# Transformer-like block: parallel sequence mixers, convolutional gated feed-forward, gated embedding, norms

A Trainium2 kernel in Tile, and a series of changes to it. Each change is traced through the code, then its result is given.

The first part walks four chunks of 512 tokens through the norm, the mixers and the output projection, and writes the residual to `x1d`. The second part takes the chunks in pairs: `load_p` and `pe_products` write embedding products to `ppd`, `h2_kb` prepares operands in 28 `hx` slots, and 22 calls of `up` per pair write to `actd`; `down`, `gates` and `fin` then finish all chunks. Weights stream through `w_load` into three `wr` slots and are split into high and low parts, of which the `wh` tag has four slots. `nc.tensor` runs in code order throughout, and `nc.sync` does so in the second part. Slots of each tag pass from one tile to the next when all accesses of the earlier tile are done.

## The inputs

The reference program's inputs, by name, type and shape:

~~~text
x: float32 [1, 2048, 1024]
p: float32 [1, 1, 2048, 256]
norm1_g: float32 [1, 1024]
w_in: float32 [1, 1024, 2304]
a_ln_g: float32 [1, 256]
a_ln_b: float32 [1, 256]
a_ws: float32 [1, 4, 128, 128]
a_bs: float32 [1, 4, 128]
b_conv_w: float32 [1, 4, 256]
b_conv_b: float32 [1, 256]
b_wa: float32 [1, 4, 64, 64]
b_ba: float32 [1, 256]
b_wx: float32 [1, 4, 64, 64]
b_bx: float32 [1, 256]
b_lam: float32 [1, 256]
c_lb: float32 [1, 256]
c_norm_g: float32 [1, 64]
d_w: float32 [1, 4, 64, 64]
d_scale: float32 [1, 256]
w_out: float32 [1, 1024, 1024]
norm2_g: float32 [1, 1024]
w_up: float32 [1, 1024, 5632]
ffn_conv_w: float32 [1, 3, 5632]
ffn_conv_b: float32 [1, 5632]
w_down: float32 [1, 2816, 1024]
norm3_g: float32 [1, 1024]
w_pe: float32 [1, 256, 1024]
w_pg: float32 [1, 1024, 1024]
final_g: float32 [1024]
~~~

## The kernel

This version passes the check below. Parts that the changes do not touch are left out, as marked.

~~~python
import itertools
from contextlib import ExitStack
from types import SimpleNamespace
import numpy as np
import concourse.bass as bass
import concourse.tile as tile
from concourse import mybir
from concourse.masks import make_identity
from concourse._compat import with_exitstack
F32 = mybir.dt.float32
F32R = mybir.dt.float32r
BF16 = mybir.dt.bfloat16
U8 = mybir.dt.uint8
AF = mybir.ActivationFunctionType
ALU = mybir.AluOpType
PSUM = bass.MemoryType.PSUM
P = 128
D = 1024
KD = 8
C = 512
NT = 4
FF = 2816
NJ = FF // P
EPS = 1e-6
ZCOL = dict(f0=1280, f1=1408, q0=1024, q1=1152, xb0=512, xb1=640, d0=2048, d1=2176,
            gb0=768, gb1=896, g0=1792, g1=1920, u0=0, u1=128)
ZB = list(ZCOL)
W_Z = {n: i for i, n in enumerate(ZB)}
W_IV = 14
W_OUT = W_IV + 4
W_UP = W_OUT + 8
W_DN = W_UP + 2 * NJ
W_PG = W_DN + NJ
W_PE = W_PG + 8
W_ALL = W_PE + 2
CN = {}
# ... lines 37 to 41 left out
NCOL = _n
NK = NJ // 2
AB11, AB12, AB22, AB21, AT2, AT1 = range(6)
DOWN = ("P1", "P6", "P7", "P5", "P3", "P4", "P2", "P2")
@with_exitstack
def trunk(ctx: ExitStack, tc: tile.TileContext, x, pT, wpk, cols, bd, wsT, bsr, masks, invd, out):
    nc = tc.nc
    V, S, G, T = nc.vector, nc.scalar, nc.gpsimd, nc.tensor
    NCH = x.shape[0]
    cst = ctx.enter_context(tc.tile_pool(name="cst", bufs=1))
    wp = ctx.enter_context(tc.tile_pool(name="wp", bufs=2))
    sm = ctx.enter_context(tc.tile_pool(name="sm", bufs=2))
    pm = ctx.enter_context(tc.tile_pool(name="pm", bufs=2, space=PSUM))
    pa = ctx.enter_context(tc.tile_pool(name="pa", bufs=4, space=PSUM))
    px = ctx.enter_context(tc.tile_pool(name="px", bufs=2, space=PSUM))
    x1d = tc.dram_tile([NCH, P, KD, C], F32, name="x1d")
    actd = tc.dram_tile([NK, P, 6, NCH // 2, C], F32, name="actd")
    ppd = tc.dram_tile([NCH, KD, P, C], F32, name="ppd")
    col = cst.tile([P, NCOL], F32, tag="col", name="col")
    ident = cst.tile([P, P], F32, tag="ident", name="ident")
    make_identity(nc, ident)
    mhalf = cst.tile([P, 16], F32, tag="mhalf", name="mhalf")
    G.memset(mhalf, -0.5)
    ones = cst.tile([P, P], F32, tag="ones", name="ones")
    V.memset(ones, 1.0)
    onesr = cst.tile([P, P], F32R, tag="onesr", name="onesr")
    V.tensor_copy(onesr, ones)
    def cc(name, i=0, n=1):
        return col[:, CN[name] + i:CN[name] + i + n]
    ctx.enter_context(tc.manual_schedule(engines={nc.tensor.engine}))
    order = []
    for c in range(NCH):
        order += [W_Z[n] for n in ("f0", "f1", "q0", "q1")] + [W_IV + i for i in range(4)]
        order += [W_Z[n] for n in ("xb0", "xb1", "d0")]
        order += [W_Z[n] for n in (("d1", "gb0") if c else ("gb0", "d1"))]
        order += [W_Z[n] for n in ("gb1", "g0", "g1", "u0", "u1")]
        order += [W_OUT + hf * 4 + kp for hf in range(2) for kp in (3, 1, 2, 0)]
    for pr in range(NCH // 2):
        order += [W_PE, W_PE + 1] + [("u", j + e * NK) for j in range(NK) for e in range(2)]
    order += [(p, kk) for p in DOWN for kk in range(NK)]
    for c in range(NCH):
        order += [W_PG + hf * 4 + kp for hf in range(2) for kp in range(4)]
    order = order[:-4]
    wq, wr, hks, NX = [], [], [], []
    wpos = [0, 0, 0]
    def w_new():
        return wp.tile([P, D], F32, tag="wr", name="wr", bufs=3)
    def w_raw(i, parts=1):
        raw = w_new()
        w = D // parts
        for n in range(parts):
            nc.sync.dma_start(raw[:, n * w:(n + 1) * w], wpk[i, :, n * w:(n + 1) * w])
        return raw
    def w_part(*src):
        raw = w_new()
        for n, (i, h) in enumerate(src):
            nc.sync.dma_start(raw[:, n * C:(n + 1) * C], wpk[i, :, h * C:(h + 1) * C])
        return raw
    def d_load(p, kk):
        r0, r1 = W_DN + 2 * kk, W_DN + 2 * kk + 1
        return dict(P1=lambda: [w_part((r0, 1))], P2=lambda: [w_part((r0, 0))], P4=lambda: [w_part((r1, 1))],
                    P5=lambda: [w_raw(r1)], P7=lambda: [w_part((r0, 1), (r1, 0))],
                    P6=lambda: [w_raw(r1), w_part((r0, 1))], P3=lambda: [w_raw(r1), w_raw(r0)])[p]()
    def d_left(p, t):
        a, a2 = t[0][:, :C], t[0][:, C:]
# ... lines 107 to 120 left out
    def w_load(parts=1):
        e = order[wpos[0]]
        if isinstance(e, tuple):
            wr.append([w_raw(W_UP + 2 * e[1] + i) for i in range(2)] if e[0] == "u" else d_load(*e))
        else:
            wr.append(w_raw(e, parts))
        wpos[0] += 1
    def w_tile(dt=F32R, name="wh"):
        return wp.tile([P, D], dt, tag=name, name=name, bufs=4)
# ... lines 130 to 138 left out
    def w_up(g, v):
        H = D // 2
        a11, a12, a21, a22 = g[:, :H], g[:, H:], v[:, :H], v[:, H:]
        x1 = w_hl(g)
        sa = hks[1].tile([P, D], F32, tag="sw", name="sa", bufs=1)
# ... lines 144 to 149 left out
        hl = [hks[1].tile([P, H], F32R, tag=t, name=t, bufs=1) for t in ("w5h", "w5l")]
# ... lines 151 to 153 left out
        def part(x, i):
            return tuple(t[:, i * H:(i + 1) * H] for t in x)
        return dict(A11=part(x1, 0), A12=part(x1, 1), S2=part(x2, 0), S1=part(x2, 1), S4=part(x3, 0),
                    S3=part(x3, 1), A22=tuple(hl))
    def is_up(n):
        return n < len(order) and isinstance(order[n], tuple) and order[n][0] == "u"
# ... lines 160 to 170 left out
    def w_load_to(n):
        while wpos[0] < len(order) and wpos[0] < n:
            w_load()
    def w_ahead(eng=None):
        def ready():
# ... lines 176 to 179 left out
            return n < wpos[2] + (2 if u else 3) and (not u or len(hks) > 1)
        while ready():
            w_load_to(wpos[1] + 1)
            w_split(eng)
        n = wpos[1]
        w_load_to(n + (1 if is_up(n) else 2))
    def w_next(expect):
        w_ahead()
        return w_take(expect)
    def w_take(expect):
        wpos[2] += 1
        i, hi, lo = wq.pop(0)
        assert i == expect, (i, expect)
        return hi, lo
    def hkt(name):
        return hks[0].tile([P, C], F32R, tag="hk", name=name)
# ... lines 196 to 202 left out
    def block_k(ps, w, hT, k, terms=((1, 0), (0, 1), (0, 0))):
        ks = slice(k * P, (k + 1) * P)
        for i, (a, b) in enumerate(terms):
            T.matmul(ps, w[a][:, ks], hT[k][b], start=(k == 0 and i == 0), stop=(k == KD - 1 and i == 2))
    def block(wi, hT):
        wh, wl = w_next(wi)
        ps = pm.tile([P, C], F32, tag="mm", name="mm")
# ... lines 210 to 212 left out
    def moving(acc, wi, act, first, last, tokens=False, ts=slice(0, C)):
        mul4(acc, w_next(wi), act, first, last, tokens, ts)
# ... lines 215 to 231 left out
    def acc4(n=NT):
        return [pa.tile([P, C], F32, tag="acc", name="acc") for _ in range(n)]
    def acc2():
        return [pm.tile([P, C], F32, tag="mm", name="mm") for _ in range(2)]
    banks = itertools.cycle((0, 0, 0, 0, 1, 1, 0, 0, 0, 0, 1, 1))
    def acc6():
        return [(pm.tile([P, C], F32, tag="mm", name="mm") if next(banks) else
                 pa.tile([P, C], F32, tag="acc", name="acc")) for _ in range(4)]
    def acc8():
        return acc2() + acc4() + [px.tile([P, C], F32, tag="mx", name="mx") for _ in range(2)]
    def n_new(nsum, rb, tmp, diag, hl=None):
        t = nsum()
        return SimpleNamespace(sum=t, sums=[t], hl=hl, hls=None, rbt=rb, tmp=tmp, diag=diag, n=0, rtag="rs", late=False)
# ... lines 245 to 249 left out
            S.activation(sq, xb, AF.Square)
        if N.n:
            V.tensor_tensor(N.sum, N.sum, sq, op=ALU.add)
        N.n += 1
    def n_split(N, eng=None):
        N.hls = split(N.sum, "ns", eng, N.hl)
    def n_ss(N, whole=False, eng=None):
        nt = N.sums[0].shape[1] // P
        ps = px.tile([P, C], F32, tag="mx", name="mx")
        ms = sm.tile([P, nt], F32, tag="ms", name="ms")
        if N.hls:
            for i, t in enumerate(N.hls):
                T.matmul(ps, onesr, t, start=(i == 0), stop=(i == 1))
            dg = N.tmp().rearrange("p (a b) -> p a b", a=nt)
            V.tensor_tensor(dg, ps.rearrange("p (a b) -> p a b", a=nt),
                            ident.unsqueeze(1).broadcast_to([P, nt, P]), op=ALU.mult)
            V.tensor_reduce(ms, dg, axis=mybir.AxisListType.X, op=ALU.add)
            V.tensor_scalar(ms, ms, 1.0 / D, EPS, op0=ALU.mult, op1=ALU.add)
        else:
            for i in range(nt):
                for t in N.sums:
                    T.matmul(ps[:, i:i + 1], t[:, i * P:(i + 1) * P], ones[:, 0:1], start=(t is N.sums[0]),
                             stop=(t is N.sums[-1]))
            V.tensor_scalar(ms, ps[:, :nt], 1.0 / D, EPS, op0=ALU.mult, op1=ALU.add)
        N.r = sm.tile([P, nt], F32, tag=N.rtag, name="rs", bufs=NCH if N.rtag == "rx" else 2)
        G.tensor_tensor(N.r, ms, mhalf[:, :nt], op=ALU.pow)
        if not N.late:
            n_diag(N, whole, eng)
    def n_diag(N, whole=False, eng=None, tag="r"):
        r = N.r
        nt = r.shape[1]
        sh = [P, nt, P]
        def diag(t, e, dt):
            d = N.diag(dt)[:, :nt * P].rearrange("p (a b) -> p a b", a=nt)
            e.tensor_tensor(d, ident.unsqueeze(1).broadcast_to(sh), t.unsqueeze(2).broadcast_to(sh), op=ALU.mult)
            return d.rearrange("p a b -> p (a b)")
# ... lines 286 to 288 left out
        rh = sm.tile([P, nt], F32R, tag=tag + "h", name="rh")
        V.tensor_copy(rh, r)
        rl = sm.tile([P, nt], F32, tag=tag + "l", name="rl")
        V.tensor_tensor(rl, r, rh.bitcast(F32), op=ALU.subtract)
        N.d = [(onesr, diag(rh.bitcast(F32), V, F32R)), (onesr, diag(rl, eng or G, F32R))]
    def n_rb(N, psum=False):
        n = N.d[0][1].shape[1]
        ps = px.tile([P, C], F32, tag="mx", name="mx")[:, :n]
# ... lines 297 to 302 left out
    def rb_pair(pr, rbp, nd):
        for i in range(2):
            N = NX[2 * pr + i]
            N.diag = nd
            N.rbt = lambda i=i: rbp[:, i]
            n_diag(N, False, V, "rx")
            n_rb(N)
        return rbp
    def n_gain(N, xb, gname, k):
        a = N.tmp()
        V.scalar_tensor_tensor(a, xb, cc(gname, k), N.rb, op0=ALU.mult, op1=ALU.mult)
        return a
    def n_out(N, xb, gname, k, hkt=None, eng=None):
        return split(n_gain(N, xb, gname, k), "hT", eng, hkt)
    def gained(ps, g, name):
        hi = hkt(name + "h")
        S.activation(hi, ps, AF.Identity, scale=g)
        lo = hkt(name + "l")
        V.scalar_tensor_tensor(lo, ps, g, hi.bitcast(F32), op0=ALU.mult, op1=ALU.subtract)
        return hi, lo
    with ExitStack() as st:
        m1 = st.enter_context(tc.tile_pool(name="m1", bufs=1))
        c1 = st.enter_context(tc.tile_pool(name="c1", bufs=1))
        xp = st.enter_context(tc.tile_pool(name="xp", bufs=4))
        hk = st.enter_context(tc.tile_pool(name="hk", bufs=28))
        hks.append(hk)
        def load1(src, c):
            xs = []
            for i in range(4):
                t = xp.tile([P, 2, C], F32, tag="x", name="x")
                nc.sync.dma_start(t, src[c, :, 2 * i:2 * i + 2])
                xs += [t[:, 0], t[:, 1]]
            return xs
        xs0 = []
        for k in range(KD):
            if k % 2 == 0:
                t = xp.tile([P, 2, C], F32, tag="x", name="x")
            xs0.append(t[:, k % 2])
            nc.sync.dma_start(xs0[k], x[0, :, k])
            if k == 0:
                nc.scalar.dma_start(col, cols)
            if k < 2:
                w_load(2)
        blk1 = c1.tile([P, 2], F32, tag="blk1", name="blk1")
        V.memset(blk1, 0.0)
        V.memset(blk1[0:64, 0:1], 1.0)
        V.memset(blk1[64:128, 1:2], 1.0)
        qbd = [c1.tile([P, 2, 2, 256], F32, tag=f"qbd{i}", name="qbd") for i in range(2)]
        att = [c1.tile([P, 8, P], F32, tag=f"att{i}", name="att") for i in range(2)]
        sbd = [c1.tile([P, 2, P], F32, tag=f"sbd{i}", name="sbd") for i in range(5)]
        halo_b = m1.tile([P, 2, 3], F32, tag="hb", name="hb", bufs=2)
        V.memset(halo_b, 0.0)
        hprev = m1.tile([P, 2], F32, tag="hprev", name="hprev", bufs=2)
        V.memset(hprev, 0.0)
        halo_d = m1.tile([P, 2, 16], F32, tag="hd", name="hd", bufs=2)
        V.memset(halo_d, 0.0)
        bdr = m1.tile([P, 2, C], F32, tag="t2", name="bdr").rearrange("p a b -> p (a b)")[:, :6 * P]
        nc.sync.dma_start(bdr, bd.rearrange("p a b -> p (a b)"))
        ws = c1.tile([P, 4, P], F32, tag="ws", name="ws")
        nc.sync.dma_start(ws, wsT)
        bst = c1.tile([P, 2, P], F32, tag="bs", name="bst")
        nc.sync.dma_start(bst, bsr)
        msk = c1.tile([P, 7, 64], U8, tag="msk", name="msk")
        mf = xp.tile([P, 7, 64], F32, tag="xo", name="mf", bufs=4)
        nc.sync.dma_start(mf, masks)
        ivd = c1.tile([P, 2, 16], F32, tag="ivd", name="ivd")
        nc.sync.dma_start(ivd, invd)
        def mt(tag, name=None, shape=None, bufs=1, dt=F32):
            return m1.tile(shape or [P, 2, C], dt, tag=tag, name=name or tag, bufs=bufs)
        def half(name, shape=None, dt=F32):
            return m1.tile(shape or [P, C], dt, tag="half", name=name, bufs=3)
        def hs(h):
            return slice(h * 64, (h + 1) * 64)
        def n_new1(tag="qk"):
            sr = mt("s4", "nl", [P, 2, 16 + C])
            ta = mt("s2", "na", [P, 2, 16 + C])
            tb = mt(tag, "nb")
            tmp = itertools.cycle([ta[:, 0, :C], ta[:, 1, :C], tb[:, 0], tb[:, 1]])
            dg = iter([mt(f"kg{i}", "nd", [P, C], dt=F32R) for i in range(2)])
            hl = iter(())
            if tag == "qk":
                t = mt("xc", "ns", dt=F32R)
                hl = iter([t[:, 0], t[:, 1]])
            return n_new(lambda: sr[:, 0, :C], lambda: sr[:, 1, :C], lambda: next(tmp), lambda dt: next(dg),
                         lambda name: next(hl))
        def c_f(st, fb, ps=None):
            if fb == 0:
                st.f = mt("f")
                st.kg = [mt(f"kg{i}", shape=[P, 2, 256]) for i in range(2)]
            f = st.f
            ps = block(W_Z[f"f{fb}"], st.h1) if ps is None else ps
            S.activation(f[:, fb], ps, AF.Tanh, scale=0.5)
            S.activation(f[:, fb], f[:, fb], AF.Identity, bias=off[:, fb:fb + 1], scale=oml[:, fb:fb + 1])
            for i in range(2):
                G.tensor_scalar(st.kg[i][:, fb], f[:, fb, i * 256:(i + 1) * 256], -1.0, 1.0, op0=ALU.mult, op1=ALU.add)
        def c_q(st, fb, ps=None):
            if fb == 0:
                st.qp = mt("qp")
                st.qk = mt("qk")
            qp, qk, f = st.qp, st.qk, st.f
            ps = block(W_Z[f"q{fb}"], st.h1) if ps is None else ps
# ... lines 404 to 410 left out
            for i in range(2):
                sl = slice(i * 256, (i + 1) * 256)
                V.scalar_tensor_tensor(qk[:, fb, sl], qp[:, fb, sl], 0.5, st.kg[i][:, fb], op0=ALU.mult, op1=ALU.mult)
        def iv(st, kp):
            if kp == 0:
                st.acc = acc4()
            moving(st.acc, W_IV + kp, st.h1[2 * kp:2 * kp + 2], kp == 0, kp == 3, True)
            if kp == 3:
                st.vi = mt("vi", shape=[P, NT, 256])
                st.va = mt("va", shape=[P, NT, 256])
                for tt in range(NT):
                    V.tensor_copy(st.vi[:, tt], st.acc[tt][:, :256])
                    S.activation(st.va[:, tt], st.acc[tt][:, 256:], AF.Gelu_apprx_tanh)
        def c_level(st, lv):
            kg, f = st.kg, st.f
            if lv == 0:
                st.tl = [None, None]
                st.qf7 = [None, None]
            B = 1 << lv
            for i in range(2):
                ps = px.tile([P, 8, 64], F32, tag="mx", name="mx")
                for n in range(2):
                    for fb in range(2):
                        o0 = (n * 2 + fb) * 2
                        rhs = qbd[i][:, :, fb, n * P:(n + 1) * P].rearrange("p h (b two r) -> p h b two r", two=2, r=B)
                        T.matmul(ps[:, o0:o0 + 2, :].rearrange("p h (b r) -> p h b r", r=B),
                                 kg[i][:, fb, n * P:(n + 1) * P], rhs[:, :, :, 1, :], start=True, stop=True)
                w = 256 // B
                if lv == 0:
                    tv = f[:, :, i * 256:(i + 1) * 256].rearrange("p a (b two) -> p a b two", two=2)
                else:
                    tv = st.tl[i].rearrange("p a (b two) -> p a b two", two=2)
                tn = mt(f"tl{i}_{lv % 2}", shape=[P, 2, w // 2])
                bsh = [P, 2, w // 2, B]
                tr = tv[:, :, :, 1].unsqueeze(3).broadcast_to(bsh)
                tlft = tv[:, :, :, 0].unsqueeze(3).broadcast_to(bsh)
                kgv = kg[i].rearrange("p a (b two r) -> p a b two r", two=2, r=B)
                G.tensor_tensor(kgv[:, :, :, 0, :], kgv[:, :, :, 0, :], tr, op=ALU.mult)
                q7 = None
                if lv == 6:
                    st.qf7[i] = mt(f"qf7_{i}", shape=[P, 2, 256])
                    q7 = st.qf7[i].rearrange("p a (b two r) -> p a b two r", two=2, r=B)
                for h in range(2):
# ... lines 454 to 463 left out
        def c_diag(st):
            st.al = sm.tile([P, 16], F32, tag="al", name="al")
            ps = px.tile([P, C], F32, tag="mx", name="mx")
            for n in range(NT):
                for fb in range(2):
                    o0 = (n * 2 + fb) * 2
                    T.matmul(ps[:, o0:o0 + 2], st.qk[:, fb, n * P:(n + 1) * P], blk1, start=True, stop=True)
            V.tensor_copy(st.al, ps[:, :16])
        def c_kt(st):
            st.kgt = mt("qk", "kgt", [P, 2, 2, 2, P])
            for i in range(2):
                ps = pa.tile([P, 2, 2, P], F32, tag="acc", name="acc")
# ... lines 476 to 479 left out
        def c_kv(st):
            st.s = []
            for i in range(2):
                pkv = pa.tile([P, 2, 2, P], F32, tag="acc", name="acc")
# ... lines 484 to 496 left out
        def c_o(st):
            st.o = []
            psos = []
            for i in range(2):
                pso = pa.tile([P, 2, 2, P], F32, tag="acc", name="acc")
# ... lines 502 to 510 left out
            ssq = sm.tile([P, 16], F32, tag="ssq", name="ssq")
# ... lines 512 to 528 left out
            orr = sm.tile([P, 16], F32, tag="orr", name="orr")
            G.tensor_tensor(orr, ssq, mhalf, op=ALU.pow)
            st.orr = orr
        def c_norm(st):
            for i in range(2):
                ov = st.o[i].rearrange("p n (h v) -> p (n h) v", v=64)
                V.tensor_tensor(ov, ov, st.orr[:, i * 8:(i + 1) * 8].unsqueeze(2).broadcast_to([P, 8, 64]), op=ALU.mult)
# ... lines 536 to 542 left out
        def c_out(st):
            for fb in range(2):
                pst = px.tile([P, C], F32, tag="mx", name="mx")
# ... lines 546 to 550 left out
        def a_ln(st):
            va = st.va
            mv = sm.tile([P, NT, 2], F32, tag="mv", name="mv")
            for tt in range(NT):
                bs6 = sm.tile([P, 6], F32, tag="bs6", name="bs6")
                V.bn_stats(bs6, va[:, tt])
                V.bn_aggr(mv[:, tt], bs6)
            rv = sm.tile([P, NT], F32, tag="rv", name="rv")
# ... lines 559 to 562 left out
        def a_bias():
            for fb in range(2):
                ps = px.tile([P, 2, P], F32, tag="mx", name="mx")
# ... lines 566 to 569 left out
        def a_sv(st, fb):
            if fb == 0:
                st.sv = mt("f", "sv")
            ps = px.tile([P, NT, P], F32, tag="mx", name="mx")
# ... lines 574 to 615 left out
        def xor(name):
            return xp.tile([P, C], F32R, tag="xo", name=name, bufs=4)
        def bdmm(ps, i, act):
            bh, bl = (t[:, i * P:(i + 1) * P] for t in bds)
            T.matmul(ps, bl, act[0], start=True, stop=False)
            T.matmul(ps, bh, act[1], start=False, stop=False)
            T.matmul(ps, bh, act[0], start=False, stop=True)
        def b_conv(st, fb):
            if fb == 0:
                st.xc = mt("xc")
                st.xs = [None, None]
                st.nhb = m1.tile([P, 2, 3], F32, tag="hb", name="hb", bufs=2)
            xc = st.xc
            ps = block(W_Z[f"xb{fb}"], st.h1)
            def tap(j):
                return cc("cw", j * 2 + fb)
# ... lines 632 to 641 left out
        def b_gates(st):
# ... lines 643 to 645 left out
            for fb in range(2):
                ps = px.tile([P, C], F32, tag="mx", name="mx")
# ... lines 648 to 650 left out
                ps = pa.tile([P, C], F32, tag="acc", name="acc")
# ... lines 652 to 654 left out
        def b_scan(st):
# ... lines 656 to 665 left out
            hp = m1.tile([P, 2], F32, tag="hprev", name="hprev", bufs=2)
# ... lines 667 to 671 left out
        def b_gb(st, fb):
            ps = block(W_Z[f"gb{fb}"], st.h1)
            gg = half("gg")
            S.activation(gg, ps, AF.Gelu_apprx_tanh)
            st.gg.append(gg)
        def b_out(st):
            for fb in range(2):
                gg = st.gg[fb]
                V.tensor_tensor(gg, gg, st.hB[:, fb], op=ALU.mult)
                st.mix[2 + fb] = split(gg, "mx")
        def d_in(st, fb):
# ... lines 683 to 690 left out
            carry.hd = m1.tile([P, 2, 16], F32, tag="hd", name="hd", bufs=2)
            V.tensor_copy(carry.hd, xd[:, :, C:])
            W = 16 + C
# ... lines 694 to 710 left out
        def d_split(st):
            st.ps = [split(st.pl[:, fb], "pl", None, xor) for fb in range(2)]
        def d_out(st):
            for fb in range(2):
                ps = pa.tile([P, C], F32, tag="acc", name="acc")
                bdmm(ps, 4 + fb, st.ps[fb])
                st.mix[6 + fb] = gained(ps, cc("ds", fb), "mx")
        with tc.manual_schedule(engines={nc.vector.engine, nc.scalar.engine}):
            N = n_new1("ti")
# ... lines 720 to 732 left out
            psf = [pa.tile([P, C], F32, tag="acc", name="acc") for _ in range(2)]
# ... lines 734 to 738 left out
            w_split(V)
            n_ss(N, eng=V)
            w_ahead(V)
            k1 = c1.tile([P, 40], F32, tag="k1", name="k1")
            def kk(i):
                return k1[:, 2 * i:2 * i + 2]
# ... lines 745 to 756 left out
            psq = [pm.tile([P, C], F32, tag="mm", name="mm")]
# ... lines 758 to 762 left out
            def scaled(i, ps):
                zs[i] = half("zs")
                V.tensor_tensor(zs[i], ps, N.rb, op=ALU.mult)
# ... lines 766 to 784 left out
        bds = [c1.tile([P, 6 * P], F32R, tag=t, name=t) for t in ("bdh", "bdl")]
        S.activation(bds[0], bdr, AF.Copy)
        G.tensor_tensor(bds[1], bdr, bds[0].bitcast(F32), op=ALU.subtract)
        carry = SimpleNamespace(hb=halo_b, hprev=hprev, hd=halo_d)
        sidx = [0]
        for c in range(NCH):
            if c:
                st = SimpleNamespace(c=c, h1=h1, mix=[None] * 8, gg=[])
                for fb in range(2):
                    c_f(st, fb)
                n_ss(NX[c - 1])
                for fb in range(2):
                    c_q(st, fb)
            rest = iter([lambda i=i: c_level(st, i) for i in range(7)])
            blocks = [lambda kp=kp: iv(st, kp) for kp in range(4)]
            blocks += [lambda: b_conv(st, 0), lambda: b_conv(st, 1), lambda: d_in(st, 0)]
            for i, blk in enumerate(blocks):
                blk()
                if c or i > 1:
                    next(rest)()
            if not c:
                b_gb(st, 0)
# ... lines 807 to 829 left out
            c_g(st, 1)
            more = c + 1 < NCH
            if more:
                xs = load1(x, c + 1)
                N = n_new1()
# ... lines 835 to 839 left out
            c_norm(st)
            h1 = []
            steps = [lambda: c_out(st)]
            if more:
                steps += [lambda: n_ss(N), lambda: n_rb(N)]
                steps += [lambda ks=ks: h1.extend([n_out(N, xs[k], "g1", k) for k in ks])
                          for ks in ((0, 1), (2, 3), (4, 5), (6,), (7,))]
            NX.append(n_new(lambda: sm.tile([P, C], F32, tag="xsum", name="xsum", bufs=1), None, lambda: half("xsq"), None))
            NX[c].rtag, NX[c].late = "rx", True
            for hf in range(2):
                acc = acc4() if hf == 0 else acc2() + acc4(2)
                for i, kp in enumerate((3, 1, 2, 0)):
                    moving(acc, W_OUT + hf * 4 + kp, st.mix[2 * kp:2 * kp + 2], kp == 3, kp == 0)
                    if steps:
                        steps.pop(0)()
                for i in range(4):
                    k = hf * 4 + i
                    xo = xp.tile([P, C], F32, tag="xo", name="xo", bufs=4)
                    nc.sync.dma_start(xo, x[c, :, k])
                    V.tensor_tensor(xo, xo, acc[i], op=ALU.add)
                    nc.sync.dma_start(x1d[c, :, k], xo)
                    n_sq(NX[c], xo)
    with ExitStack() as st:
        c2 = st.enter_context(tc.tile_pool(name="c2", bufs=1, reuse_waits="tile"))
        hks.append(c2)
        st.enter_context(tc.manual_schedule(engines={nc.sync.engine}))
        NP = NCH // 2
        hal = c2.tile([P, 2 * NJ, 2], F32, tag="hal", name="hal")
        G.memset(hal, 0.0)
        def At(name, shape=(P, 2, C), dt=F32):
            return c2.tile(list(shape), dt, tag="A", name=name, bufs=6)
        def Ht(name, shape=(P, 2, C), dt=F32):
            return c2.tile(list(shape), dt, tag="hx", name=name, bufs=28)
        def tt(name, dt=F32, tag="t", bufs=4):
            return c2.tile([P, C], dt, tag=tag, name=name, bufs=bufs)
        def gt(name, dt=F32):
            return tt(name, dt, "g", 8)
        def nd(dt):
            return tt("nd", dt)
        def n_new2():
            return n_new(lambda: gt("nsum"), lambda: gt("rb"), lambda: tt("nt"), nd, lambda name: tt(name, F32R))
        def hl2(src, mk, eng=None, name="h"):
            hi = mk(name + "h", dt=F32R)
            S.activation(hi, src, AF.Copy)
            lo = mk(name + "l", dt=F32R)
            (eng or V).tensor_tensor(lo, src, hi.bitcast(F32), op=ALU.subtract)
            return hi, lo
        def halves(hl):
            return [tuple(t[:, i] for t in hl) for i in range(2)]
        def load_p(c):
            raw = At("pr")
            nc.sync.dma_start(raw, pT[:, :, c * C:(c + 1) * C])
            hi, lo = [[gt("p", F32R) for _ in range(2)] for _ in range(2)]
            for k in range(2):
                S.activation(hi[k], raw[:, k], AF.Copy)
                V.tensor_tensor(lo[k], raw[:, k], hi[k].bitcast(F32), op=ALU.subtract)
            return list(zip(hi, lo))
        def pe_products(pr, pts, stores):
            for hf in range(2):
                w = w_next(W_PE + hf)
                for e in range(2):
                    c = 2 * pr + e
                    acc = acc6()
                    mul4(acc, w, pts[e], True, True)
                    for i in range(4):
                        t = tt("pe")
                        S.activation(t, acc[i], AF.Copy)
                        stores.append((ppd[c, hf * 4 + i], t))
        def flush(stores):
            for _ in range(4):
                nc.sync.dma_start(*stores.pop(0))
        def h2_rows(pr, kb):
            rows = []
            for k in (kb, kb + 4):
                r = At("hr")
                nc.sync.dma_start(r, x1d[2 * pr:2 * pr + 2, :, k].rearrange("c p t -> p c t"))
                rows.append(r)
            return rows
        def h2_kb(rows, kb, rbp, ops):
            b1, b2 = rows
            for r, k in zip(rows, (kb, kb + 4)):
                V.scalar_tensor_tensor(r, r, cc("g2", k), rbp, op0=ALU.mult, op1=ALU.mult)
            b11 = Ht("b11", dt=F32R)
            S.activation(b11[:, 0], b1[:, 0], AF.Copy)
            V.tensor_tensor(b11[:, 1], b1[:, 0], b11[:, 0].bitcast(F32), op=ALU.subtract)
            ops["B11"].append((b11[:, 0], b11[:, 1]))
            for n, o in zip(("B21", "B22"), halves(hl2(b2, Ht, V, "b2"))):
                ops[n].append(o)
            V.tensor_tensor(b1[:, 0], b1[:, 1], b1[:, 0], op=ALU.subtract)
            V.tensor_tensor(b1[:, 1], b2[:, 1], b1[:, 1], op=ALU.subtract)
            V.tensor_tensor(b2[:, 1], b2[:, 1], b1[:, 0], op=ALU.subtract)
            V.tensor_tensor(b2[:, 0], b2[:, 0], b2[:, 1], op=ALU.subtract)
            for n, o in zip(("T4", "T2"), halves(hl2(b2, Ht, V, "tb"))):
                ops[n].append(o)
            for n, o in zip(("T1", "T3"), halves(hl2(b1, Ht, V, "ta"))):
                ops[n].append(o)
        def new_ops():
            return {n: [] for n in ("B11", "B21", "B22", "T1", "T2", "T3", "T4")}
# ... lines 938 to 943 left out
        def acc1():
            return pa.tile([P, C], F32, tag="acc", name="acc")
        t1s = {}
        def up(pr, j, ops, pend):
            w = w_next(("u", j))[0]
            rows = []
            for e in range(2):
                rows.append(At("cr", (P, 2 + 2 * C)))
            cg, cv = rows
            lt, rt = slice(2, 2 + C), slice(2 + C, 2 + 2 * C)
            def halo(r, e, after):
                with tc.issue_after(after.ins):
                    S.activation(r[:, :2], hal[:, 2 * j + e], AF.Copy)
            a = pm.tile([P, C], F32, tag="mm", name="mm")
            prod(a, w["A11"], ops["B11"], True, False)
            halo(cg, 0, S.activation(cg[:, lt], a, AF.Copy))
            if pend:
                pend()
            b = acc1()
            prod(b, w["A12"], ops["B21"], True, True)
            V.tensor_tensor(cg[:, lt], cg[:, lt], b, op=ALU.add)
            prod(a, w["S2"], ops["T2"], False, False)
            S.activation(cg[:, rt], a, AF.Copy)
            e = acc1()
            prod(e, w["S1"], ops["T1"], True, False)
            prod(a, w["S3"], ops["T3"], False, True)
            halo(cv, 1, S.activation(cv[:, lt], a, AF.Copy))
            V.tensor_tensor(cv[:, rt], cv[:, lt], e, op=ALU.add)
            c = acc1()
            prod(c, w["A22"], ops["T4"], True, True)
            V.tensor_tensor(cv[:, lt], cv[:, lt], c, op=ALU.add)
            def conv(r, e):
                ch = j + e * NJ
                w0, w1, w2 = (cc("fw", t * 44 + ch) for t in range(3))
                if pr + 1 < NP:
                    G.tensor_copy(hal[:, 2 * j + e], r[:, 2 * C:])
                y = At("y", (P, 2 * C))
                S.activation(y, r[:, 2:], AF.Identity, bias=cc("fb", ch), scale=w2)
                V.scalar_tensor_tensor(y, r[:, 1:1 + 2 * C], w1, y, op0=ALU.mult, op1=ALU.add)
                V.scalar_tensor_tensor(y, r[:, 0:2 * C], w0, y, op0=ALU.mult, op1=ALU.add)
                return y
            yv = conv(cv, 1)
            def finish():
                prod(e, w["S4"], ops["B22"], False, True)
                V.tensor_tensor(cg[:, rt], cg[:, rt], e, op=ALU.add)
                yg = conv(cg, 0)
                S.activation(yg, yg, AF.Gelu_apprx_tanh)
                V.tensor_tensor(yg, yg, yv, op=ALU.mult)
                kk = j % NK
                l, r = yg[:, :C], yg[:, C:]
                t = tt("ts")
                if j < NK:
                    V.tensor_tensor(t, r, l, op=ALU.subtract)
                    t1s[kk] = t
                    st = ((AB11, l), (AB12, r), (AT1, t))
                else:
                    V.tensor_tensor(t, r, t1s.pop(kk), op=ALU.subtract)
                    st = ((AB21, l), (AB22, r), (AT2, t))
                for o, v in st:
                    nc.sync.dma_start(actd[kk, :, o, pr], v)
            return finish
        def load_x(X, i):
            t = Ht("x2")
            nc.sync.dma_start(t, x1d[X.c, :, 2 * i:2 * i + 2])
            X.xt.append(t)
            X.xs += [t[:, e] for e in range(2)]
        RIGHT = dict(P1=(AB11,), P2=(AB21,), P3=(AB22,), P4=(AB21, AT2), P5=(AT1,), P6=(AT2,), P7=(AB22, AB12))
        def d_right(p, kk, q=None):
# ... lines 1012 to 1017 left out
            if q is None:
                if len(src) > 1:
                    V.tensor_tensor(src[0], src[0], src[1], op=ALU.subtract)
                return halves(hl2(src[0], Ht, V, "a"))
            t = Ht("a1", dt=F32R)
            S.activation(t[:, 0], src[0][:, 0], AF.Copy)
            V.tensor_tensor(t[:, 1], src[0][:, 0], t[:, 0].bitcast(F32), op=ALU.subtract)
# ... lines 1025 to 1042 left out
        def d_ahead():
            while len(ahead) < 3:
                e = next(rights, None)
                if e is None:
                    break
                ahead.append(d_right(*e))
        def add(X, k, ps):
            V.tensor_tensor(X.xs[k], X.xs[k], ps, op=ALU.add)
        def down(Xs):
            todo = [(0, 0), (0, 1), (2, 0), (2, 1), (1, 0), (1, 1), (3, 0), (3, 1)]
            todo += [(c, i) for i in (2, 3) for c in (0, 2, 1, 3)]
            side = [lambda c=c, i=i: load_x(Xs[c], i) for c, i in todo]
            d_ahead()
            def acc():
                a = acc8()
                return [a[:4], a[4:]]
            def to(a, *what):
                for q in range(2):
                    for i in range(4):
                        for e, h in what:
                            add(Xs[2 * q + e], 4 * h + i, a[q][i])
            a = acc()
            both = (0, 1)
            d_prod("P1", a, both, True, False, side[:11])
            to(a, (0, 0))
            d_prod("P6", a, both, False, False, side[11:])
            to(a, (1, 0))
            d_prod("P7", a, both, False, True)
            to(a, (0, 1), (1, 1))
            a = acc()
            d_prod("P5", a, both, True, False)
            to(a, (1, 1))
            d_prod("P3", a, both, False, True)
            to(a, (1, 0))
            def sums(c, ks):
                for k in ks:
                    n_sq(Xs[c].N, Xs[c].xs[k])
            a = acc()
            side = [lambda c=c, k=k: sums(c, (2 * k, 2 * k + 1)) for c in (1, 3) for k in range(4)]
            d_prod("P4", a, both, True, True, side + [lambda: [n_split(Xs[c].N, V) for c in (1, 3)]])
            to(a, (0, 1))
            a = [acc4(), None]
            side = [lambda: None, lambda: n_ss(Xs[1].N), lambda: None, lambda: n_rb(Xs[1].N),
                    lambda: n_ss(Xs[3].N), lambda: None, lambda: n_rb(Xs[3].N), lambda: sums(0, range(4, 6)),
                    lambda: sums(0, range(6, 8)), lambda: sums(2, range(4, 6)), lambda: sums(2, range(6, 8))]
            d_prod("P2", a, (0,), True, True, side)
            for i in range(4):
                add(Xs[0], i, a[0][i])
                sums(0, (i,))
            n_split(Xs[0].N, V)
            a = [None, acc2() + acc4(2)]
            d_prod("P2", a, (1,), True, True, [lambda: None] * 4 + [lambda: n_ss(Xs[0].N), lambda: None, lambda: n_rb(Xs[0].N)])
            for i in range(4):
                add(Xs[2], i, a[1][i])
                sums(2, (i,))
            n_split(Xs[2].N, V)
        def h3_piece(X, kp, mk=At):
            a = At("h3")
            for e in range(2):
                V.scalar_tensor_tensor(a[:, e], X.xs[2 * kp + e], cc("g3", 2 * kp + e), X.N.rb, op0=ALU.mult, op1=ALU.mult)
            return halves(hl2(a, mk, name="h3"))
        def gate(xv, t, pe, sq):
            V.scalar_tensor_tensor(t, t, 1.0, pe, op0=ALU.add, op1=ALU.mult)
            V.scalar_tensor_tensor(xv, t, 0.5, xv, op0=ALU.mult, op1=ALU.add)
            sq(xv)
        def load_pe(X, k):
            t = At("pl")
            for e in range(2):
                nc.sync.dma_start(t[:, e], ppd[X.c, k + e])
            return t
# ... lines 1113 to 1121 left out
        def gates(X, mh, sides):
            def piece(kp):
                if len(X.h3) <= kp:
                    X.h3.append(h3_piece(X, kp, Ht))
                return X.h3[kp]
            acc = stream(W_PG + mh * 4, piece, sides)
            for i in range(4):
                k = mh * 4 + i
                if i % 2 == 0:
                    pl = load_pe(X, k)
                t = tt("tg")
                S.activation(t, acc[i], AF.Tanh, scale=0.5)
                gate(X.xs[k], t, pl[:, i % 2], lambda xv: n_sq(X.NF, xv))
        def fin(X, N, ks, ts=slice(0, C)):
            for k in ks:
                for e in range(2):
                    xv = X.xt[k][:, e, ts]
                    V.scalar_tensor_tensor(xv, xv, cc("fg", 2 * k + e), N.rb, op0=ALU.mult, op1=ALU.mult)
                nc.sync.dma_start(out[X.c, :, 2 * k:2 * k + 2, ts], X.xt[k][:, :, ts])
        js = [j + e * NK for j in range(NK) for e in range(2)]
        for pr in range(NP):
            ops, stores = new_ops(), []
            rows = h2_rows(pr, 0)
            if pr:
                pend()
            else:
                n_ss(NX[NCH - 1])
            rbp = rb_pair(pr, c2.tile([P, 2, C], F32, tag="rbp", name="rbp", bufs=1), nd)
            pts = [load_p(2 * pr + i) for i in range(2)]
            pend = None
            pe_products(pr, pts, stores)
            for kb in range(4):
                nxt = h2_rows(pr, kb + 1) if kb < 3 else None
                h2_kb(rows, kb, rbp, ops)
                rows = nxt
                flush(stores)
            for j in js:
                pend = up(pr, j, ops, pend)
        pend()
        Xs = [SimpleNamespace(c=c, xt=[], xs=[], h3=[], N=n_new2()) for c in range(NCH)]
        down(Xs)
        P0 = None
        for c in (1, 3, 0):
            X = Xs[c]
            X.NF = n_new2()
            s = {}
            if P0 is not None:
                s = {1: [lambda X=P0: n_ss(X.NF)], 2: [lambda X=P0: (n_rb(X.NF), fin(X, X.NF, range(4)))]}
            gates(X, 0, s)
            s = {1: [lambda: n_ss(Xs[2].N)], 3: [lambda: n_rb(Xs[2].N)]} if c == 1 else {}
            gates(X, 1, s)
            n_split(X.NF, V)
            P0 = X
        X = Xs[2]
        X.NF = NF = n_new2()
        s = {1: [lambda: n_ss(P0.NF)], 2: [lambda: (n_rb(P0.NF), fin(P0, P0.NF, range(4)))]}
        wt = []
        def w_stay(i):
            raw = w_raw(W_PG + 4 + i)
            wt.extend(halves(hl2(raw.rearrange("p (a b) -> p a b", a=2), Ht, V, "wt")))
        for i in range(4):
            s.setdefault(i, []).append(lambda i=i: w_stay(i))
        gates(X, 0, s)
        h3 = [h for p in X.h3 for h in p]
# ... lines 1186 to 1190 left out
        for ti in range(2):
            ts = slice(ti * 256, ti * 256 + 256)
            sums = [NF.sum[:, ts]]
            NT_ = SimpleNamespace(sums=sums, hls=None, rbt=NF.rbt, diag=NF.diag, rtag="rs", late=False)
# ... lines 1195 to 1201 left out
            for i in range(4):
                for k in range(KD):
                    sl = slice(i * P, (i + 1) * P)
                    for j, (a, b) in enumerate(((1, 0), (0, 1), (0, 0))):
                        T.matmul(acc[i][:, ts], wt[k][a][:, sl], h3[k][b][:, ts], start=(k == 0 and j == 0),
                                 stop=(k == KD - 1 and j == 2))
                t = tt("tg")[:, ts]
                S.activation(t, acc[i][:, ts], AF.Tanh, scale=0.5)
                gate(X.xs[4 + i][:, ts], t, pe[i][:, ts], sq)
                if ti and i == 0:
                    n_ss(N0)
                if ti and i == 1:
                    n_rb(N0)
# ... lines 1215 to 1219 left out
        N = NT_
        n_ss(N, True)
        n_rb(N, True)
        fin(X, N, range(4), ts)
def layout(x, p, norm1_g, w_in, a_ln_g, a_ln_b, a_ws, a_bs, b_conv_w, b_conv_b, b_wa, b_ba, b_wx, b_bx, b_lam, c_lb,
           c_norm_g, d_w, d_scale, w_out, norm2_g, w_up, ffn_conv_w, ffn_conv_b, w_down, norm3_g, w_pe, w_pg, final_g):
    A = lambda t: np.asarray(t)
    x = A(x)[0]
    SEQ = x.shape[0]
    w_in, w_out, w_up, w_down, w_pe, w_pg = (A(t)[0] for t in (w_in, w_out, w_up, w_down, w_pe, w_pg))
    def blk(w, c0):
        return w.reshape(KD, P, -1)[:, :, c0:c0 + P].transpose(1, 0, 2).reshape(P, D)
    def mov(w, kp, c0):
        return w.reshape(-1, P, w.shape[1])[2 * kp:2 * kp + 2, :, c0:c0 + C].transpose(1, 0, 2).reshape(P, D)
# ... lines 1234 to 1245 left out
    def cl(v):
        return A(v).reshape(-1, P).T
# ... lines 1248 to 1260 left out
    for lv in range(7):
        B = 1 << lv
# ... lines 1263 to 1273 left out
_INS = ["x", "pT", "wpk", "cols", "bd", "wsT", "bsr", "masks", "invd"]
def kernel(**inputs):
# ... lines 1276 to 1280 left out
    for name in _INS:
        a = lay[name]
        arrays[f"in_{name}_dram"] = a
        args.append(nc.dram_tensor(f"in_{name}_dram", a.shape, mybir.dt.from_np(a.dtype), kind="ExternalInput").ap())
    shape = lay["x"].shape
    o = nc.dram_tensor("out_0_dram", shape, F32, kind="ExternalOutput").ap()
# ... lines 1287 to 1292 left out
~~~

## The check

Each version is built for the chip and then run in the instruction-level simulator with its race detector on. The run must end, and the outputs must be finite and agree with the reference within bounds. A version can fail by a data race (a PSUM bank conflict among them), a semaphore race, a deadlock, NaN or inf, wrong values, a read of memory that it has not written, or a refusal by the build. The simulator fills memory that was never written with NaN and refuses most reads of bytes that still belong to an earlier tile. Tile gives a tile its slot at its first write; tiles of one tag take their slots in the order in which the code first writes them, while other ready work may be reordered; a deadlock over slots is found when the kernel is built.

## Change 1, to the kernel above

~~~diff
--- before.py
+++ after.py
@@ -906,7 +906,7 @@
                         S.activation(t, acc[i], AF.Copy)
                         stores.append((ppd[c, hf * 4 + i], t))
         def flush(stores):
-            for _ in range(4):
+            while stores:
                 nc.sync.dma_start(*stores.pop(0))
         def h2_rows(pr, kb):
             rows = []
@@ -1154,9 +1154,9 @@
                 nxt = h2_rows(pr, kb + 1) if kb < 3 else None
                 h2_kb(rows, kb, rbp, ops)
                 rows = nxt
-                flush(stores)
             for j in js:
                 pend = up(pr, j, ops, pend)
+                flush(stores)
         pend()
         Xs = [SimpleNamespace(c=c, xt=[], xs=[], h3=[], N=n_new2()) for c in range(NCH)]
         down(Xs)
~~~

The change makes `flush` empty `stores` in one call and moves that call from the `kb` loop to after each `up`. Two things are to be checked: whether the weight loads that `up` queues on `nc.sync` ahead of the stores can complete while `pe` tiles hold the four `t` slots, and whether the later `h2_rows` loads can get `A` slots before any store is issued.

`pe_products` copies 2 x 2 x 4 = 16 products into `pe` tiles on the four `t` slots, each returned by its store. Copies of the first `acc6()` fill `t`. The second `acc6()` holds two `pm` and two `pa` banks whose copies cannot start, and the third needs two `pm` banks. `nc.tensor` runs in code order, so it stops in `hf` 1.

On `nc.sync`, also in code order, the first `up` queues both raw loads of `("u", 1)` before `flush`. The three `wr` slots hold the pair of `("u", 11)` and the first tile of `("u", 1)`. `w_up` of `("u", 11)` needs `wh` slots, all four held by `W_PE + 1` and `x1`, `x2`, `x3` of `("u", 0)` until the `hf` 1 and `up` products run. The second load waits on the stopped products, they on `t`, and `t` on stores behind that load.

The `h2_rows` loads get past: `load_p` and `h2_kb` release `A` tiles using `g`, `hx` and `rbp`, with no `t` slot.

Verdict: it deadlocks.

Result: the version deadlocked.

~~~text
DeadlockException: Deadlock detected!
Tile w5h_6471 (needed by I-6473, InstActivation from kernel.py::151) is waiting for a slot of tag 'w5h' (without tag= or offset=, a tile's tag is its name) of pool 'c2' (bufs=1); all of that tag's slots are held by w5h_6278.
Tile pe_6257 (needed by I-6258, InstActivation from kernel.py::906) is waiting for a slot of tag 't' of pool 'c2' (bufs=4); all of that tag's slots are held by pe_6221, pe_6223, pe_6225, pe_6227.
Tile wh_6458 (needed by I-6460, InstActivation from kernel.py::134) is waiting for a slot of tag 'wh' (without tag= or offset=, a tile's tag is its name) of pool 'wp' (bufs=4); all of that tag's slots are held by wh_6068, wh_6265, wh_6272, wh_6282.
[cut]
~~~

## Change 2, to the kernel above

~~~diff
--- before.py
+++ after.py
@@ -906,7 +906,7 @@
                         S.activation(t, acc[i], AF.Copy)
                         stores.append((ppd[c, hf * 4 + i], t))
         def flush(stores):
-            for _ in range(4):
+            while stores:
                 nc.sync.dma_start(*stores.pop(0))
         def h2_rows(pr, kb):
             rows = []
~~~

The change makes `flush` issue every entry left in `stores` instead of four per call. Two things are to be checked: whether `pe_products` can finish through the four `t` slots without anything queued on `nc.sync` behind the sixteen stores, and whether the `h2_rows` and weight loads now behind those stores still arrive without a cycle of waits.

`pe_products` reads `pts` and the weights `W_PE` and `W_PE + 1`, all queued on `nc.sync` before the sixteen stores. Also ahead are `("u", 0)`, `("u", 11)` and `h2_rows(pr, 1)`. The first four copies fill the four `t` slots with no store and free their banks, so both chunks' `hf` 0 products run and `W_PE` gives up its `wh` slot. `("u", 0)` is then split, its raw tiles leave `wr`, and both loads of `("u", 11)` fit. The queue reaches the stores, and store n frees the slot for copy n + 4. All sixteen drain.

Behind them stand `h2_rows(pr, 2)`, `h2_rows(pr, 3)` and the loads queued by `up`. Their data goes to `h2_kb` and to `up`, whose products follow those of `pe_products` on `nc.tensor`, so no store waits for them. Two `hr`, two `pr` and two `hr` tiles fill the six `A` slots; the splits in `load_p` and `h2_kb(rows, 0, ...)` release four, using `g`, seven of 28 `hx` slots and `rbp`. The waits run one way.

Verdict: it passes the check.

Result: the version passed the check.

## Change 3, on top of change 2

~~~diff
--- before.py
+++ after.py
@@ -875,7 +875,7 @@
         def gt(name, dt=F32):
             return tt(name, dt, "g", 8)
         def nd(dt):
-            return tt("nd", dt)
+            return gt("nd", dt)
         def n_new2():
             return n_new(lambda: gt("nsum"), lambda: gt("rb"), lambda: tt("nt"), nd, lambda name: tt(name, F32R))
         def hl2(src, mk, eng=None, name="h"):
@@ -1142,21 +1142,21 @@
         for pr in range(NP):
             ops, stores = new_ops(), []
             rows = h2_rows(pr, 0)
+            pts = [load_p(2 * pr + i) for i in range(2)]
             if pr:
                 pend()
             else:
                 n_ss(NX[NCH - 1])
             rbp = rb_pair(pr, c2.tile([P, 2, C], F32, tag="rbp", name="rbp", bufs=1), nd)
-            pts = [load_p(2 * pr + i) for i in range(2)]
             pend = None
             pe_products(pr, pts, stores)
             for kb in range(4):
                 nxt = h2_rows(pr, kb + 1) if kb < 3 else None
                 h2_kb(rows, kb, rbp, ops)
                 rows = nxt
-                flush(stores)
             for j in js:
                 pend = up(pr, j, ops, pend)
+                flush(stores)
         pend()
         Xs = [SimpleNamespace(c=c, xt=[], xs=[], h3=[], N=n_new2()) for c in range(NCH)]
         down(Xs)
~~~

The change allocates `nd` from tag `g`, calls `load_p` before `pend` and `rb_pair`, and moves `flush` from the `kb` loop to after each `up`. Two things are to be checked: whether `nc.sync` can reach the stores while `pe` tiles hold the four `t` slots, and whether `rb_pair`'s `nd` tiles can get `g` slots while `pts` is live.

`flush(stores)` now follows `up`, whose `w_next` queues both raw loads of `("u", 1)` on `nc.sync` first. By then three `wr` slots would hold the pair of `("u", 11)` and one tile of `("u", 1)`, and `("u", 11)` can be split only after `hf` 1 products that need the `t` slots those stores free. That is a circle, but it needs four written `pe` tiles. A `pe` tile is copied from a product of `pe_products`, which comes after `rb_pair`, so the second place is met first.

At `pr` 0 `load_p` writes 2 chunks x (2 high + 2 low) = 8 `p` tiles, filling the eight `g` slots. They stay live as `pts` until the products of `pe_products` read them. `rb_pair` then calls `n_diag`, whose first `diag` writes `gt("nd", dt)`, the ninth `g` tile.

That `nd` waits for a `p` slot, and the slot waits for `pe_products`. `nc.tensor` runs in code order, so `pe_products` stands behind `n_rb`, and `n_rb` needs `nd` in `N.d`. None of the eight slots returns, and `rbp` is never completed.

Verdict: it deadlocks.

Result: the version deadlocked.

~~~text
DeadlockException: Deadlock detected!
Tile rh_9588 (needed by I-9589, InstTensorCopy from kernel.py::290) is waiting for a slot of tag 'rxh' of pool 'sm' (bufs=2); all of that tag's slots are held by rh_6169, rh_6181.
Tile wh_6282 (needed by I-6284, InstActivation from kernel.py::134) is waiting for a slot of tag 'wh' (without tag= or offset=, a tile's tag is its name) of pool 'wp' (bufs=4); all of that tag's slots are held by wh_6036, wh_6068, wh_6265, wh_6272.
Tile nd_6173 (needed by I-6174, InstTensorTensor from kernel.py::284) is waiting for a slot of tag 'g' of pool 'c2' (bufs=8); all of that tag's slots are held by p_6141, p_6142, p_6143, p_6144, p_6151, p_6152, p_6153, p_6154.
[cut]
~~~

## Change 4, to the kernel above

~~~diff
--- before.py
+++ after.py
@@ -875,7 +875,7 @@
         def gt(name, dt=F32):
             return tt(name, dt, "g", 8)
         def nd(dt):
-            return tt("nd", dt)
+            return gt("nd", dt)
         def n_new2():
             return n_new(lambda: gt("nsum"), lambda: gt("rb"), lambda: tt("nt"), nd, lambda name: tt(name, F32R))
         def hl2(src, mk, eng=None, name="h"):
~~~

The change allocates the `nd` tiles from tag `g`, with eight slots, instead of tag `t`, with four. Two things are to be checked: whether `rb_pair`'s `nd` tiles release their `g` slots in time for the tiles of `load_p` that follow, and whether the `nsum` and `rb` tiles live in `down` and `gates` leave `g` slots for each `nd` tile there.

`rb_pair` makes two `nd` tiles for each of two norms, and `n_rb(N)` consumes each pair from `N.d` right after `n_diag`. The two `load_p` calls then write 2 x 4 = 8 `p` tiles. With four `nd` in eight slots, four `p` tiles start at once and four follow the `n_rb` products. On `nc.tensor`, in code order, those precede `pe_products`, the reader of `pts`, so no `nd` waits for a later `p`. At `pr` 1 the older `p` tiles were read by earlier products.

In `down`, `n_split` moves the sums of `Xs[1]` and `Xs[3]` into `t` tiles and frees their `g` slots. Next come two `nd` and one `rb` for each of them and `nsum` for `Xs[0]` and `Xs[2]`: 3 + 3 + 2 = 8, even with no `nd` freed. For `Xs[0]`, two `rb`, one `nsum`, two `nd` and one `rb` make 6. In `gates`, three `rb`, one running `nsum`, two `nd` and a new `rb` make 7, and each chunk's `rb` ends with its `h3` pieces. In the printed lines the final halves need at most 1 + 3 + 3 = 7.

Verdict: it passes the check.

Result: the version passed the check.
